# A change to a kernel

A Trainium2 kernel in raw Bass. Each change is traced through the code before it is run; then its result is given, and at the end why.

## The inputs

From the reference program:

~~~python
D_MODEL = 1024
BATCH = 1
SEQ = 256
DEPTH = 1
ATTN_HEAD_DIM = 64
ATTN_HEADS = D_MODEL // ATTN_HEAD_DIM
ATTN_KV_HEADS = ATTN_HEADS // 4
ATTN_GROUP = ATTN_HEADS // ATTN_KV_HEADS
WINDOW = 128
MLSTM_HEADS = 8
MLSTM_V_DIM = D_MODEL // MLSTM_HEADS
MLSTM_QK_DIM = MLSTM_V_DIM // 2
MLSTM_CHUNK = 64
CONV_WIDTH = 4
GATE_SOFTCAP = 15.0
D_FF = ((8 * D_MODEL // 3 + 127) // 128) * 128
FFN_RESIDUAL_WEIGHT = 0.5
NORM_EPS = 1e-6
SZ_AQ = ATTN_HEADS * ATTN_HEAD_DIM
SZ_AK = ATTN_KV_HEADS * ATTN_HEAD_DIM
SZ_AV = ATTN_KV_HEADS * ATTN_HEAD_DIM
SZ_MQ = MLSTM_HEADS * MLSTM_QK_DIM
SZ_MK = MLSTM_HEADS * MLSTM_QK_DIM
SZ_MV = MLSTM_HEADS * MLSTM_V_DIM
SZ_MO = MLSTM_HEADS * MLSTM_V_DIM
SZ_MI = MLSTM_HEADS
SZ_MF = MLSTM_HEADS
SZ_GATES = 2 * D_MODEL
F_OFFSET = SPLIT_POINTS[7]
IN_WIDTH = SPLIT_POINTS[8] + SZ_GATES
MEM_TOKENS = 256
EPS = 1e-6
GLA_HEADS = 4
GLA_DK = 64
GLA_DV = 128
GLA_GATE_RANK = 16
GLA_GATE_NORM = 16.0
GLA_CHUNK = 64
MLA_HEADS = 8
MLA_V = 64
def setup_inputs(seed=0):
    out = dict(first_inputs(seed))
    for name, value in second_inputs(seed + 1).items():
        if name != "x":
            out[name + "_2"] = value
    return out
def setup_inputs(seed=0):
    import zlib
    import numpy as np
    out = dict(_drawn_inputs(seed))
    spreads = {}
    factors = {'attn_sinks': 7.427,
     'mlstm_head_norm': 2.941,
     'norm_mix_2': 3.087,
     'gla_gate_b_2': 2.87,
     'gla_out_norm_2': 7.546,
     'mla_q_a_norm_2': 8.0,
     'mla_kv_a_norm_2': 8.0,
     'mla_q_norm_2': 8.0,
     'mla_k_norm_2': 8.0,
     'norm_xa_2': 8.0,
     'norm_mem_2': 8.0,
     'xa_q_norm_2': 8.0,
     'xa_k_norm_2': 8.0,
     'norm_ffn_2': 13.47,
     'ffn_conv_b_2': 18.749}
    for name, (base, spread) in spreads.items():
        noise = np.random.default_rng([zlib.crc32(name.encode()), seed]).standard_normal(out[name].shape)
        drawn = base * np.exp(spread * noise) if base else spread * noise
        out[name] = __import__('jax').numpy.asarray(drawn.astype(out[name].dtype))
    for name, factor in factors.items():
        out[name] = (out[name] * factor).astype(out[name].dtype)
    return out
~~~

## The kernel

This version passes the check below. Parts that the changes do not touch are left out, as marked.

~~~python
import numpy as np
import concourse.bass as bass
from concourse import mybir
from contextlib import ExitStack
P = 128
T = 256
TB = T // P
D = 1024
DC = D // P
FF = 2816
FC = FF // P
FP = FC // 2
# ... lines 13 to 15 left out
EPS = 1e-6
NEG = -1.0e30
C_ID, C_ONE = 0, 128
# ... lines 19 to 31 left out
STAGES = [("f1u", 22, 22), ("f1d", 8, 4), ("wq", 4, 4), ("wkv", 2, 2), ("wmqk", 4, 4), ("wmv", 4, 4),
          ("wmo", 4, 4), ("wg", 8, 8), ("pa", 4, 4), ("pm", 4, 4), ("wo", 4, 4), ("f2u", 22, 22), ("f2d", 8, 4),
          ("w2", 2, 2), ("ukv", 1, 0), ("uq", 1, 4), ("gg", 6, 6), ("xk", 2, 2),
# ... lines 35 to 41 left out
def shared_signals():
    kinds = [
        ("norm", ("hi", "lo"), (4, 4), [(f"n{k}", 1) for k in (1, 2, 3, 5, 6, 8)]),
        ("norm", ("sq", "ps", "ss"), (4, 3, 1), [(f"n{k}", 1) for k in (2, 3, 5, 6, 8)]),
        ("norm", ("sd", "rs"), (1, 1), [(f"n{k}", 1) for k in (1, 2, 3, 5, 8)]),
        ("norm", ("rc", "sp"), (1, 1), [(f"n{k}", 1) for k in (1, 2, 5)]),
        ("norm", ("hs",), (1,), [(f"n{k}", 1) for k in (3, 8)]),
        ("softmax", ("mx", "ex", "sc", "tp", "pt", "pv", "yo"), (4, 4, 1, 1, 1, 1, 1), [("at", 8), ("ml", 4), ("xa", 2)]),
        ("ff", ("hh", "hl", "si", "sr"), (1, 1, 1, 1), [("f1u", FP), ("f2u", FP), ("f3u", FP)]),
    ]
    found = {}
    for kind, signals, each, stages in kinds:
        for sig, n in zip(signals, each):
            base = 0
            for st, units in stages:
                found[f"{st}_{sig}"] = (f"{kind}_{sig}", base)
                base += n * units
    chains = {
        "mixer2_dve": [("e7", 1), ("mem_lo", 4), ("kpe", 1), ("la_lo", 1), ("rho2", 1), ("kv_e", 1), ("kv_rd", 1), ("akv", 1),
                       ("rho7", 1), ("k_ss", 4), ("k_ms", 1), ("gl_zr", 1), ("eq", 1), ("kt", 1), ("qt", 1), ("gl_cum", 2),
                       ("gl_d", 1), ("q_ss", 4), ("q_ms", 1), ("gl_am", 2), ("gl_S", 3), ("gl_ss", 2), ("gl_ms", 1),
                       ("gl_y", 2), ("e6", 1), ("xq_y", 2), ("xf_ms", 1)],
# ... lines 64 to 70 stand in the diff
    for sem, order in chains.items():
        base = 0
        for sig, n in order:
            found[sig] = (sem, base)
            base += n
    return found
SHARED = shared_signals()
WIDE = ("n3", "n8")
MIX = 20
def shape_constants():
    c = np.zeros((P, C_ALL), np.float32)
    i = np.arange(P)
    c[i, C_ID + i] = 1
    c[:, C_ONE:C_ONE + P] = 1
    q, k = i[:, None], i[None, :]
    c[:, C_PREV:C_PREV + P] = np.where(k > q, 0, NEG)
    c[:, C_OWN:C_OWN + P] = np.where(k <= q, 0, NEG)
    c[:, C_OWN2:C_OWN2 + P] = np.where(k <= q, 0, NEG)
    c[:, C_RESET:C_RESET + T] = np.arange(T) % 64 != 0
    c[:, C_GLA:C_GLA + P] = (q // 64 == k // 64) & (q <= k)
    for h in range(8):
        c[:, C_HOT + h * 8 + h] = 1
    c[:, C_INV:C_INV + 16] = np.float32(10000.0) ** (-np.arange(16).astype(np.float32) / np.float32(16))
    c[:, C_EPS] = EPS
    return c
def build(nc, A, consts, out):
    f32, f32r, i32 = mybir.dt.float32, mybir.dt.float32r, mybir.dt.int32
    ALU, ACT = mybir.AluOpType, mybir.ActivationFunctionType
    MUL, ADD, SUB, MAX, MIN = ALU.mult, ALU.add, ALU.subtract, ALU.max, ALU.min
    SLAB0, ACC0, SLABS = first_numbers()
    ctx = ExitStack()
    with ctx:
# ... lines 103 to 105 left out
        def S(name):
            name = SHARED.get(name, (name, 0))[0]
            if name not in sems:
                sems[name] = ctx.enter_context(nc.semaphore("s_" + name))
            return sems[name]
        def signal(name, count):
            return S(name), SHARED.get(name, (name, 0))[1] + count
# ... lines 113 to 118 left out
        xn = sb("xn", [P, DC, T])
# ... lines 120 to 139 left out
        vv = sb("vv", [P, 4])
# ... lines 141 to 236 left out
                cqh = sb("cqh", [P, 3, T], f32r, scope=s1)
# ... lines 238 to 263 left out
        Q = [ctx.enter_context(nc.psum_tensor(f"part{i}", [P, 512], f32)) for i in range(6)]
        ident = cst[:, C_ID:C_ID + P]
        ones = cst[:, C_ONE:C_ONE + P]
# ... lines 267 to 279 left out
        w0 = xn
# ... lines 281 to 285 left out
        ytok = xn[:, :, :].rearrange("p c t -> p (c t)").rearrange("p (b f) -> p b f", b=TB)
        xtok = ytok
        qsq = xn[:, :, :].rearrange("p (j c) t -> p j (c t)", c=2)
# ... lines 289 to 303 left out
        def acc_freed(eng, n, i=0):
            eng.wait_ge(*signal(f"acc_free{n % 2}", n // 2 + 1 + i))
# ... lines 306 to 322 left out
        EXTRA = {SLAB0["w2"]: "pe", SLAB0["uq"]: "uq", SLAB0["ukv"]: "ukv"}
# ... lines 324 to 328 left out
        def parts(kind, t, slot):
# ... lines 330 to 336 left out
            if kind == "uq":
                return [(w[:, 0:768], r[:, 0:768]), (w[:, 768:1536], r[:, 768:1536])]
            return [(w[:, 0:512], r[:, 0:512]), (w[:, 512:1024], r[:, 512:1024])]
        def split_hi(act, s, i=0, only=None):
            if s >= SLABS:
                return
            loaded(act, s, i)
            if s == VALUES:
                act.wait_ge(*signal("gates_in", 16))
            slot = s % 2
            if s in EXTRA:
                slab_used(act, s - 2)
                todo = parts(EXTRA[s], wh, slot)
                for n, (d, r) in enumerate(todo):
                    ins = nc.scalar.activation(d, r, ACT.Copy)
                ins.then_inc(S("w_hi"), 2)
                return
            nk, nw = shape_of(s)
            for half, (a, b) in enumerate(halves(nk)):
                if only is not None and half != only:
                    continue
                if s >= 2:
                    slab_used(act, s - 2, i, half if shape_of(s - 2) == (nk, nw) and s - 2 not in EXTRA else 1)
                nc.scalar.activation(wh[:, slot, a * nw:b * nw], raw[:, slot, a * nw:b * nw],
                                     ACT.Copy).then_inc(S("w_hi"), 1)
        def split_lo(dve, s, i=0, only=None):
            if s >= SLABS:
                return
            slot = s % 2
            if s in EXTRA:
                dve.wait_ge(*signal("w_hi", 2 * s + 2))
                for (d, r), (h, _) in zip(parts(EXTRA[s], wl, slot), parts(EXTRA[s], wh, slot)):
                    ins = nc.vector.tensor_tensor(d, r, f(h), SUB)
                ins.then_inc(S("w_lo"), 2)
                return
            nk, nw = shape_of(s)
            for half, (a, b) in enumerate(halves(nk)):
                if only is not None and half != only:
                    continue
                dve.wait_ge(*signal("w_hi", 2 * s + half + 1 + 4 * i))
                nc.vector.tensor_tensor(wl[:, slot, a * nw:b * nw], raw[:, slot, a * nw:b * nw],
                                        f(wh[:, slot, a * nw:b * nw]), SUB).then_inc(S("w_lo"), 1)
        block = ctx.enter_context(nc.Block())
        @block.sync
        def _(sp):
# ... lines 382 to 392 left out
            def load(s, i, src, kind=None):
# ... lines 394 to 398 left out
                elif kind == "uq":
                    d = raw[:, s % 2, 0:1536].rearrange("p (k c) -> p k c", k=2)
                elif kind == "ukv":
# ... lines 402 to 498 left out
            s0 = SLAB0["w2"]
# ... lines 500 to 502 left out
            load(SLAB0["uq"], 0, A["mla_w_uq_2"][0].rearrange("(k p) c -> p k c", p=P), "uq")
            for k, c in enumerate((J_V, J_K, J_Q, J_V + 256, J_OG, J_OG + 256)):
                load(SLAB0["gg"] + k, 0, win2[:, :, c:c + 256])
            kv = A["xa_w_kv_2"][0].rearrange("(k p) c -> p k c", p=P)
            many("xk", kv, 0)
            many("wo2", A["w_out_2"][0].rearrange("(k p) c -> p k c", p=P), 0)
            many("xq", A["xa_w_q_2"][0].rearrange("(k p) c -> p k c", p=P), 0)
            many("xv", kv, 512)
            xow = A["xa_w_o_2"][0].rearrange("(k p) c -> p k c", p=P)
            for k in range(2):
                load(SLAB0["xo"] + k, 0, xow[:, :, k * 512:(k + 1) * 512])
            feed_forward("f3u", "f3d", A["ffn_w_gate_2"][0], A["ffn_w_up_2"][0], A["ffn_w_down_2"][0])
            rows_out = out[0].rearrange("(b p) c -> p b c", p=P)
            for q in range(3):
                c = slice(q * 256, (q + 1) * 256)
                acc_freed(sp, ACC0["f3d"] + q)
                sp.dma_start(rows_out[:, :, c], xtok[:, :, c]).then_inc(S("stored"), 16)
            for b in range(TB):
                sp.wait_ge(*signal("res", b + 1))
                sp.dma_start(rows_out[:, b, 768:D], xtok[:, b, 768:D]).then_inc(S("stored"), 16)
            sp.wait_ge(*signal("stored", 16 * 5))
        @block.tensor
        def _(pe):
            mm = nc.tensor.matmul
            def normed_input(st):
# ... lines 528 to 544 stand in the diff
            def norm_spread(st):
                pe.wait_ge(*signal(st + "_rc", 1))
                last = 4 if st == "n5" else 2
                for n in range(last):
                    ins = mm(Q[0][:, n * P:(n + 1) * P], rcol[:, n:n + 1].broadcast_to([P, P]), ident,
                             start=n == 0, stop=n == last - 1, skip_group_check=True)
                ins.then_inc(S(st + "_sp"), 1)
            def rows_of_x():
                acc_freed(pe, ACC0["xo"] + 2)
                acc_freed(pe, ACC0["xo"] + 3)
                for b in range(TB):
                    for g in range(2):
                        for c in range(4):
                            ins = nc.tensor.transpose(Q[1 + 2 * b + g][:, c * P:(c + 1) * P],
                                                      xT[:, 4 * g + c, b * P:(b + 1) * P], ident)
                        ins.then_inc(S("res_ps"), 1)
            def two_transposes(bank):
                if bank is Q[4]:
                    pe.wait_ge(*signal("g1_ok", 1))
                nc.tensor.transpose(bank[:, 0:124], ident[0:124, :], ident[0:124, 0:124])
                nc.tensor.transpose(bank[:, P:P + 120], ident[0:120, :], ident[0:120, 0:120])
            def late(st):
                if st == "n8":
                    return lambda k: k == 6 and (rows_of_x(), norm_spread(st))
                return lambda k: k == 6 and norm_spread(st)
            def open_acc(n, i=0):
                if n >= 2:
                    acc_freed(pe, n - 2, i)
            def product(s, i, nk, n, xh, xl, k0=0, first=True, last=True, tokens=False,
                        before=None, width=P, part=None, used=(1, 1), nw=256, c0=0):
                o, slot = L[n % 2], s % 2
                for half, (ka, kb) in enumerate(halves(nk)):
# ... lines 577 to 579 left out
                    for k in range(ka, kb):
                        if before is not None:
                            before(k)
                        for m in range(2):
# ... lines 584 to 596 left out
                            for q, (a, b) in enumerate(three):
                                ins = mm(dst, a, b, start=st and q == 0, stop=en_ and q == 2, skip_group_check=True)
                    if used[half]:
                        ins.then_inc(S("w_used"), used[half])
            def opening(name, st, xh, xl, extra=None):
# ... lines 602 to 604 left out
                if st == "n1":
                    product(s + 1, 0, 8, n + 1, xh, xl, before=lambda k: (k == 4 and norm_spread(st), k == 6 and two_transposes(Q[4])))
# ... lines 607 to 623 left out
            def last_columns(s, n):
                banks = (L[n % 2], Q[5])
                for r in range(2):
                    slot = (s + r) % 2
                    for half, (ka, kb) in enumerate(halves(11)):
# ... lines 629 to 632 left out
                        for k, m in order:
                            c, t = slice(k * 256, (k + 1) * 256), slice(m * P, (m + 1) * P)
                            xa, xb = hh[:, 11 * r + k, t], hl[:, 11 * r + k, t]
                            for q, (a, b) in enumerate(((xa, wh[:, slot, c]), (xb, wh[:, slot, c]), (xa, wl[:, slot, c]))):
                                ins = mm(banks[m][:, 0:T], a, b, start=r + k + q == 0, stop=r == 1 and k == 10 and q == 2,
                                         skip_group_check=True)
# ... lines 639 to 664 left out
            def attention(st, units, scores, prob, probT, values, outputs):
                def do_scores(u):
                    if u >= 1:
                        pe.wait_ge(*signal(st + "_mx", 4 * u))
                    for hh_ in range(4):
                        q, k = scores(u, hh_)
                        w = k.shape[1]
                        ins = mm(Q[hh_ % 2][:, (hh_ // 2) * 256:(hh_ // 2) * 256 + w], q, k,
                                 start=True, stop=True, skip_group_check=True)
# ... lines 674 to 683 left out
                def do_outputs(u):
# ... lines 685 to 688 left out
                    for lo, hi, o0, hs in outputs:
                        for b in range(units[u]):
# ... lines 691 to 693 left out
                            ins = mm(bank[lo:hi, o0:o0 + P * len(hs)], v, x, start=b == 0 and o0 == 0,
                                     stop=b == units[u] - 1, skip_group_check=True)
# ... lines 696 to 700 left out
            def turning(n):
                for _ in range(n):
                    mm(Q[0][:, 0:P], ident, ident, start=True, stop=True, skip_group_check=True)
# ... lines 704 to 736 left out
            for half, (ka, kb) in enumerate(halves(8)):
                lo_ready(pe, VALUES, 0, half)
                for k in range(ka, kb):
                    c = slice(k * GW, (k + 1) * GW)
                    for m in range(2):
                        t = slice(m * P, (m + 1) * P)
                        mm(banks[m][:, 0:GW], ah[:, k, t], wh[:, slot, c], start=k == 0, stop=False, skip_group_check=True)
                        mm(banks[m][:, 0:GW], al[:, k, t], wh[:, slot, c], start=False, stop=False, skip_group_check=True)
                        ins = mm(banks[m][:, 0:GW], ah[:, k, t], wl[:, slot, c], start=False, stop=k == 7, skip_group_check=True)
                ins.then_inc(S("w_used"), 1)
            def gate_rows():
                acc_freed(pe, ACC0["wkv"] + 1)
# ... lines 749 to 769 left out
            def m_scores(h):
                p0 = 64 * (h % 2)
                bank = Q[h % 6]
                for b in range(TB):
                    ks = qk[p0:p0 + 64, 4 + h // 2, b * P:(b + 1) * P]
                    qs = qk[p0:p0 + 64, h // 2, b * P:T]
                    ins = mm(bank[:, b * 256:b * 256 + T - b * P], ks, qs, start=b == 0, stop=True, skip_group_check=True)
# ... lines 777 to 788 left out
            def m_numerators(g):
# ... lines 790 to 792 left out
                for n, h in enumerate(M_HEADS[g]):
                    first, second = numer(g, 0)[:, n, :], numer(g, 1)[:, n, :]
                    mm(first, w0[:, h, 0:P], mv[:, 0, h, :], start=n == 0, stop=True, skip_group_check=True)
                    mm(second, w0[:, h, P:T], mv[:, 0, h, :], start=n == 0, stop=False, skip_group_check=True)
                    ins = mm(second, w1[:, h, :], mv[:, 1, h, :], start=False, stop=True, skip_group_check=True)
# ... lines 798 to 839 left out
            def memory_in(q, r):
                if (q, r) == (0, 1):
                    pe.wait_ge(*signal("mem_in", 16))
                    transpose_in(memraw, "mem_ps", Q[2:6])
            feed_forward("f2u", "f2d", "n3", between=memory_in)
            def key_sums():
                pe.wait_ge(*signal("la_sq", 1))
                for b in range(TB):
                    mm(Q[1][:, b:b + 1], sq[:, 2, b * P:(b + 1) * P], ones[:, 0:1], start=b == 0, stop=True,
                       skip_group_check=True)
                pe.wait_ge(*signal("kpe", 1))
                for b in range(TB):
                    ins = nc.tensor.transpose(Q[1][:, 64 + 32 * b:96 + 32 * b], kr[32:64, b * P:(b + 1) * P],
                                              cst[32:64, C_ID + 32:C_ID + 64])
                ins.then_inc(S("kv_ps"), 1)
            def query_sums():
                pe.wait_ge(*signal("kv_rd", 1))
                acc_freed(pe, ACC0["w2"] + 1)
                for c in range(2):
                    for b in range(TB):
                        ins = mm(Q[1][:, 2 + b:3 + b], sq[:, 3, c * T + b * P:c * T + (b + 1) * P], ones[:, 0:1],
                                 start=c + b == 0, stop=c == 1, skip_group_check=True)
                ins.then_inc(S("qs_ps"), 1)
            def gate_logits():
                acc_freed(pe, ACC0["w2"])
                for c in range(2):
                    ins = mm(Q[0][:, c * T:(c + 1) * T], w2g[0:16, c * P:(c + 1) * P], alr,
                             start=c == 0, stop=True, skip_group_check=True)
                ins.then_inc(S("gl_z"), 1)
# ... lines 869 to 883 stand in the diff
            lo_ready(pe, s, 0, 1)
            for j in range(4):
                t, w = slice((j % 2) * P, (j % 2 + 1) * P), slice((j // 2) * 512, (j // 2 + 1) * 512)
                mm(Q[2 + j][:, :], cqh[:, 2, t], wh[:, s % 2, w], start=True, stop=False)
                mm(Q[2 + j][:, :], cql[:, 2, t], wh[:, s % 2, w], start=False, stop=False)
                ins = mm(Q[2 + j][:, :], cqh[:, 2, t], wl[:, s % 2, w], start=False, stop=True)
                if j < 3:
                    ins.then_inc(S("uk_ps"), 1)
# ... lines 892 to 901 stand in the diff
                    w = slice(k * 768 + (j // 2) * 384, k * 768 + (j // 2 + 1) * 384)
                    mm(dst, cqh[:, k, t], wh[:, s % 2, w], start=k == 0, stop=False)
                    mm(dst, cql[:, k, t], wh[:, s % 2, w], start=False, stop=False)
                    ins = mm(dst, cqh[:, k, t], wl[:, s % 2, w], start=False, stop=k == 1)
                if j < 3:
                    ins.then_inc(S("uq_ps"), 1)
                else:
                    ins.then_inc(S("w_used"), 2)
            HEAD_BANKS = (Q[0], Q[1], Q[4], Q[5], Q[2], Q[3], Q[4], Q[5])
            def head_transposes(i):
                b, g = i // 2 % 2, i // 4
                if i >= 6:
                    pe.wait_ge(*signal("kq_in", i - 3))
                for h in range(4):
                    c = (4 * g + h) * 96
                    ins = nc.tensor.transpose(HEAD_BANKS[i][0:96, h * P:(h + 1) * P], (qt if i % 2 else kt)[:, b, c:c + 96], ident)
                ins.then_inc(S("kq_T"), 1)
            def ml_scores(u):
                g, blk = u // 2, u % 2
                pe.wait_ge(*signal("kq_in", 8 if g else 2 + 2 * blk))
                if u >= 1:
                    pe.wait_ge(*signal("ml_pt", u))
                for h in range(4):
                    ins = mm(Q[h % 2][:, (h // 2) * 256:(h // 2) * 256 + (blk + 1) * P],
                             qh[0:96, 4 * g + h, blk * P:(blk + 1) * P], kh[0:96, 4 * g + h, 0:(blk + 1) * P],
                             start=True, stop=True, skip_group_check=True)
# ... lines 928 to 934 left out
            def ml_outputs(u):
# ... lines 936 to 938 left out
                for h in range(4):
                    c = (4 * g + h) * 64
                    for b in range(blk + 1):
                        ins = mm(Q[4][:, h * 64:(h + 1) * 64], probT2[:, b, h * P:(h + 1) * P], vm[:, b, c:c + 64],
                                 start=h + b == 0, stop=b == blk, skip_group_check=True)
                ins.then_inc(S("ml_pv"), 1)
            def gl_scores():
                acc_freed(pe, ACC0["gg"] + 1)
# ... lines 947 to 951 left out
                acc_freed(pe, ACC0["gg"] + 2)
                for c in range(2):
                    for b in range(TB):
                        for e in range(2):
                            p0 = 64 * e
                            t = slice(b * P, (b + 1) * P)
                            ins = mm(Q[2 + e][:, c * 256 + b * P:c * 256 + (b + 1) * P], ki[p0:p0 + 64, c, t], qd[p0:p0 + 64, c, t],
                                     start=c == 0 and b == 0, stop=True, skip_group_check=True)
                ins.then_inc(S("gl_att"), 1)
            def gl_increment(k):
                if k == 0:
                    pe.wait_ge(*signal("gl_ketok", 1))
                    acc_freed(pe, ACC0["gg"])
                    acc_freed(pe, ACC0["gg"] + 3)
# ... lines 966 to 969 left out
                for c in range(2):
                    ins = mm(bank[:, c * 256:(c + 1) * 256], ketok[p0:p0 + 64, k // 2, c * P:(c + 1) * P],
                             gv[p0:p0 + 64, k // 2, c * 256:(c + 1) * 256], start=c == 0, stop=True, skip_group_check=True)
                ins.then_inc(S("gl_dS"), 1)
            def gl_outputs():
                pe.wait_ge(*signal("gl_S", 3))
                for e in range(2):
                    bank, p0 = (Q[5], Q[2])[e], 64 * e
                    for b in range(TB):
                        for c in range(2):
                            o, h = b * 256 + c * P, 2 * c + e
                            mm(bank[:, o:o + P], att[:, e, c * 256 + b * P:c * 256 + (b + 1) * P], gv[:, b, h * P:(h + 1) * P],
                               start=b + c == 0, stop=False, skip_group_check=True)
                    for k in range(1, 4):
                        r0 = 64 * (k % 2)
                        for c in range(2):
                            o = k // 2 * 256 + c * P
                            ins = mm(bank[r0:r0 + 64, o:o + P], qd[p0:p0 + 64, c, k * 64:(k + 1) * 64],
                                     stt_[p0:p0 + 64, k - 1, c, :], start=False, stop=True, skip_group_check=True)
# ... lines 989 to 1060 left out
            def xq_sums(r):
                acc_freed(pe, ACC0["xq"] + r)
                if r == 0:
                    pe.wait_ge(*signal("e6", 1))
                for c in range(2):
                    for b in range(TB):
                        h = 2 * r + c
                        ins = mm(Q[1][:, b * 4 + h:b * 4 + h + 1], sq[:, 2 + r, c * T + b * P:c * T + (b + 1) * P], ones[:, 0:1],
                                 start=r + c + b == 0, stop=True, skip_group_check=True)
                ins.then_inc(S("xq_ss"), 1)
            def xa_scores(u):
# ... lines 1072 to 1074 left out
                for h in range(4):
                    ins = mm(Q[2 + 2 * u + h // 2][:, (h % 2) * 256:(h % 2 + 1) * 256], xqt[:, h, u * P:(u + 1) * P], xkf[:, h, :],
                             start=True, stop=True, skip_group_check=True)
# ... lines 1078 to 1084 left out
            def xa_outputs(u, pair):
                pe.wait_ge(*signal("xa_pt", u + 1))
                acc_freed(pe, ACC0["xv"] + pair)
                for c in range(2):
                    h = 2 * pair + c
                    for b in range(TB):
                        ins = mm(Q[pair][:, u * 256 + c * P:u * 256 + (c + 1) * P], (probT2, probT3)[u][:, b, h * P:(h + 1) * P],
                                 xv[:, b, h * P:(h + 1) * P], start=u + c + b == 0, stop=b == 1, skip_group_check=True)
# ... lines 1093 to 1129 left out
        def _(act):
            A_ = nc.scalar.activation
            def norm_part(st, g, ready, j, src=xT, xh=ah):
# ... lines 1133 to 1137 left out
                if st == "n5":
                    for c in (2 * j, 2 * j + 1):
                        ins = A_(xn[:, c, :], src[:, c, :], ACT.Square, scale=col(V_FIN32 + c))
# ... lines 1141 to 1150 left out
            def norm_root(st):
                if st == "n5":
                    act.wait_ge(*signal("n5_v", 1))
                    A_(root[:, 0:4], vv[:, 0:4], ACT.Sqrt).then_inc(S(st + "_sd"), 1)
                elif st in WIDE:
                    act.wait_ge(*signal(st + "_ss", 1))
                    A_(std[:, 0:T], Q[0][:, 0:T], ACT.Sqrt, bias=eps).then_inc(S(st + "_sd"), 1)
                else:
                    act.wait_ge(*signal(st + "_ss", 1))
                    A_(root[:, 0:2], Q[0][:, T:T + 2], ACT.Sqrt, bias=eps).then_inc(S(st + "_sd"), 1)
            def from_accs(name):
                n = ACC0[name]
                return lambda e, j: acc_freed(e, n + j)
            def stage_loop(name, nslabs, evac, st=None):
                s, n = SLAB0[name], ACC0[name]
                def body(i, last):
                    for r in range(2):
# ... lines 1168 to 1171 left out
                        if st is not None and isinstance(i, int) and i == 0 and r == 1:
                            norm_root(st)
# ... lines 1174 to 1177 left out
            def feed_forward(up, down, st, conv=False, part=None, between=None):
                s, n = SLAB0[up], ACC0[up]
                def body(i, last):
# ... lines 1181 to 1184 left out
                    if isinstance(i, int) and i == 0 and st != "n1":
                        norm_root(st)
# ... lines 1187 to 1189 left out
                    else:
                        acc_freed(act, n, i)
# ... lines 1192 to 1196 left out
                    acc_freed(act, n + 1, i)
# ... lines 1198 to 1237 left out
            A_(root[:, 2:4], ones[:, 0:2], ACT.Sqrt).then_inc(S("roots"), 1)
# ... lines 1239 to 1252 left out
            for b in range(TB):
                if b:
                    act.wait_ge(*signal("x_sq", b))
                A_(stmp[:, :, :].rearrange("p a t -> p (a t)"), xraw[:, b, :], ACT.Square, scale=1.0 / 32,
                   accum_out=vv[:, b:b + 1]).then_inc(S("x_sq"), 1)
# ... lines 1258 to 1260 left out
            A_(root[:, 0:2], vv[:, 0:2], ACT.Sqrt, bias=vv[:, 2:3]).then_inc(S("n1_sd"), 1)
# ... lines 1262 to 1275 left out
            def with_gains(e, j):
                acc_freed(e, ACC0["f1d"] + j)
# ... lines 1278 to 1281 left out
            def sigmoid(m):
                name, v, dst, k = ("wmo", V_BMO, sigo, m - 8) if m < 12 else ("wg", V_BG, gate, m - 12)
                acc_freed(act, ACC0[name] + k)
# ... lines 1285 to 1302 left out
            for m in range(MIX):
# ... lines 1304 to 1322 left out
                elif m == 8:
                    act.wait_ge(*signal("m_colr", 1))
                    A_(ecol[:, :, :], cols[:, 1, :, :], ACT.Exp).then_inc(S("m_en"), 1)
                elif m == 16:
# ... lines 1327 to 1330 left out
                elif m == 17:
# ... lines 1332 to 1334 left out
                elif m == 19:
# ... lines 1336 to 1345 left out
            for j in range(4):
                act.wait_ge(*signal("mo_y", j + 1))
                A_(pairs(bh, j), pairs(xn, j), ACT.Copy).then_inc(S("mo_hi"), 1)
# ... lines 1349 to 1352 left out
                act.wait_ge(*signal("mg", k + 1))
                A_(pairs(ch, k), mgs[:, :], ACT.Copy).then_inc(S("mg_hi"), 1)
            updating("wo", lambda j: norm_part("n3", V_FFN2, from_accs("wo"), j))
            def memory_hi(q):
                if q == 0:
                    act.wait_ge(*signal("mem_in", 16))
                    for b in range(TB):
                        if b:
                            act.wait_ge(*signal("mem_sq", b))
                        A_(stmp[:, :, :].rearrange("p a t -> p (a t)"), memraw[:, b, :], ACT.Square, scale=1.0 / 32,
                           accum_out=ms7[:, b:b + 1]).then_inc(S("mem_sq"), 1)
                elif q < 3:
                    for j in (2 * q - 2, 2 * q - 1):
                        act.wait_ge(*signal("mem_ps", j + 1))
                        for c in range(2):
                            ins = A_(mo[:, 2 * j + c, :], Q[2 + j][:, c * T:(c + 1) * T], ACT.Copy, scale=col(V_MEM + 2 * j + c))
                        ins.then_inc(S("mem_hi"), 1)
            feed_forward("f2u", "f2d", "n3", part=lambda j: norm_part("n5", V_MIX2, from_accs("f2d"), j), between=memory_hi)
            s, n = SLAB0["w2"], ACC0["w2"]
            split_hi(act, s + 1)
            slab_used(act, s)
            A_(cqh[:, 2, :], L[n % 2][:, 0:T], ACT.Copy, scale=col(V_KVA))
# ... lines 1375 to 1395 stand in the diff
                else:
                    slab_used(act, SLAB0["ukv"])
                A_(sq[:, j // 2, j % 2 * 256:j % 2 * 256 + 256].rearrange("p (h e) -> p h e", h=4), by_head(Q[2 + j][:, :], 4)[:, :, 0:64],
                   ACT.Square).then_inc(S("k_sq"), 1)
            def query_squares(j):
                if j < 3:
                    act.wait_ge(*signal("uq_ps", j + 1))
                else:
                    slab_used(act, SLAB0["uq"])
                A_(qsq[:, j, 0:384], L[(ACC0["uq"] + j) % 2][:, 0:384], ACT.Square).then_inc(S("q_sq"), 1)
            def values_in(j):
                b, g = j % 2, j // 2
                A_(by_head(vm[:, b, g * 256:(g + 1) * 256], 4), by_head(Q[2 + j][:, :], 4)[:, :, 64:P], ACT.Copy,
                   scale=akv[:, b:b + 1]).then_inc(S("vm"), 1)
            def heads_in(i):
                b, g = i // 2 % 2, i // 4
                act.wait_ge(*signal("kq_T", i + 1))
                bank = (Q[0], Q[1], Q[4], Q[5], Q[2], Q[3], Q[4], Q[5])[i]
                x = by_head(bank[0:96, :], 4)
                if i % 2:
                    ins = A_(qh[0:96, 4 * g:4 * g + 4, b * P:(b + 1) * P], x, ACT.Copy)
                else:
# ... lines 1418 to 1492 left out
            acc_freed(act, ACC0["gg"] + 4)
# ... lines 1494 to 1501 left out
            def xk_squares(r):
                acc_freed(act, ACC0["xk"] + r)
# ... lines 1504 to 1590 left out
        def _(dve):
            V = nc.vector
            steps = [0]
            def link(ins, n=1):
                ins.then_inc(S("dve_step"), 1)
                steps[0] += 1
                dve.wait_ge(*signal("dve_step", steps[0]))
# ... lines 1598 to 1640 left out
            def feed_forward(up, down, st, conv=False, low=None, between=None):
                s, n = SLAB0[up], ACC0[up]
                def body(i, last):
# ... lines 1644 to 1654 left out
                    if conv:
                        for j in range(3):
                            for m in range(2):
                                w = vec[:, bass.ds(V_FCW + j * FC + m + i * 2, 1)]
                                o, x = gcv[:, m * T:(m + 1) * T], gpad[:, m, j:j + T]
                                if j == 0:
                                    if m == 0:
                                        acc_freed(dve, n, i)
# ... lines 1663 to 1669 left out
                    elif not isinstance(i, int) or i > 0:
# ... lines 1671 to 1726 left out
            def attention(st, units, prob, scale, mask, yout, sink=None):
# ... lines 1728 to 1741 left out
                def divide(u):
                    w = units[u] * P
                    dve.wait_ge(*signal(st + "_ex", 4 * u + 4))
                    if sink:
                        dve.wait_ge(*signal(st + "_se", u + 1))
                        link(V.tensor_tensor(rsm[:, u % 2, :], rsm[:, u % 2, :], rs2[:, u % 2, :], ADD))
                    link(V.reciprocal(rin[:, u % 2, :], rsm[:, u % 2, :]))
# ... lines 1749 to 1755 left out
            V.memset(vv[:, 2:3], EPS).then_inc(S("first_eps"), 1)
# ... lines 1757 to 1771 left out
            def narrow_inputs(q):
# ... lines 1773 to 1776 left out
                link(V.tensor_copy(vec[:, P:P + VEC1], Q[4][:, P:P + VEC1]))
                V.tensor_scalar(vec[:, V_FIN32:V_FIN32 + 8], vec[:, V_FINAL:V_FINAL + 8], 1.0 / 32, None, MUL).then_inc(S("gains"), 1)
                link(V.tensor_tensor(vec[:, V_MIX2:V_MIX2 + 8], vec[:, V_MIX2:V_MIX2 + 8], vec[:, V_FINAL:V_FINAL + 8], MUL))
# ... lines 1780 to 1790 left out
                link(V.tensor_copy(posf[:, :], posi[:, :]))
                link(V.tensor_tensor(ang[:, :, :], across(posf[:, :], 16),
                                     cst[:, C_INV:C_INV + 16].rearrange("p (a c) -> p a c", a=1).broadcast_to([P, TB, 16]), MUL))
                link(V.tensor_scalar(turn[:, :, :], ang[:, :, :], float(1 / TWO_PI), MAGIC, MUL, ADD))
                link(V.tensor_scalar(turn[:, :, :], turn[:, :, :], MAGIC, None, SUB))
                for c in (c1, c2, c3):
                    link(V.scalar_tensor_tensor(ang[:, :, :], turn[:, :, :], -c, ang[:, :, :], MUL, ADD))
                link(V.tensor_scalar(quarter[:, :, :], ang[:, :, :], float(np.pi / 2), None, ADD))
                link(V.tensor_scalar(tmpr[:, :, :], quarter[:, :, :], float(np.pi), TWO_PI, ALU.is_gt, MUL))
                link(V.tensor_tensor(quarter[:, :, :], quarter[:, :, :], tmpr[:, :, :], SUB))
# ... lines 1801 to 1806 left out
            def with_bias(name, dst, v):
                def evac(i, r):
                    k = 2 * i + r
                    scaled_out(name, k, dst(k))
                    acc_freed(dve, ACC0[name] + k)
# ... lines 1812 to 1827 left out
            acc_freed(dve, n)
# ... lines 1829 to 1874 left out
            def m_gates():
                dve.wait_ge(*signal("m_e", 2))
                link(V.tensor_tensor_scan(Gc[:, :], cst[0:8, C_ONE:C_ONE + 1].broadcast_to([8, T]), lse[:, :], 0.0, MUL, ADD))
# ... lines 1878 to 1888 left out
            def m_sums(g):
# ... lines 1890 to 1897 left out
                link(ins)
                for b in range(TB):
                    ins = V.tensor_tensor(dcol[:, b, heads], dcol[:, b, heads], numer(g, b)[:, :, P], MAX)
                link(ins)
# ... lines 1902 to 1904 left out
                link(ins)
            def m_normed():
                dve.wait_ge(*signal("m_sd", 1))
                link(V.reciprocal(ssm[:, :, :], ssm[:, :, :]))
# ... lines 1909 to 1914 left out
            def m_gated():
                for j in range(4):
                    dve.wait_ge(*signal("mo_T", j + 1))
                    for c in range(2):
                        h = 2 * j + c
                        ins = V.scalar_tensor_tensor(xn[:, h, :], Q[j][:, c * T:(c + 1) * T], col(V_HEAD + h), sigo[:, h, :], MUL, MUL)
                    ins.then_inc(S("mo_y"), 1)
            s_mix = SLAB0["wmqk"]
            for m in range(MIX):
# ... lines 1924 to 1935 left out
                elif m < 8:
# ... lines 1937 to 1942 left out
                elif m == 6:
# ... lines 1944 to 1946 left out
                elif 8 <= m < 16:
                    conv(m - 8)
                elif m == 17:
                    for h in range(6):
                        m_weighted(h)
                elif m == 18:
# ... lines 1953 to 1955 left out
                elif m == 19:
# ... lines 1957 to 1964 left out
            link(V.scalar_tensor_tensor(dcol[:, :, :], dcol[:, :, :], P * EPS, dcol[:, :, :], MUL, MUL))
# ... lines 1966 to 1973 left out
            lows("mo", xn, bh, bl, 4)
# ... lines 1975 to 1977 left out
            acc_freed(dve, ACC0["pa"] + 2)
            acc_freed(dve, ACC0["pa"] + 3)
            for k in range(4):
                s, n = SLAB0["pm"] + k, ACC0["pm"] + k
                split_lo(dve, s + 1)
                slab_used(dve, s)
                V.tensor_tensor(mgb[:, :], L[n % 2][:, :], pairs(gate, 4 + k), MUL).then_inc(free_sem(n), 1)
                acc_freed(dve, n)
                V.tensor_tensor(mgs[:, :], mgb[:, :], pairs(gate, k), ADD).then_inc(S("mg"), 1)
                dve.wait_ge(*signal("mg_hi", k + 1))
                V.tensor_tensor(pairs(cl, k), mgs[:, :], f(pairs(ch, k)), SUB).then_inc(S("mg_lo"), 1)
            updating("wo", add_to_x("wo", SLAB0["wo"], ACC0["wo"]), lambda j: norm_low("n3", V_FFN2, j))
            def memory_lo(q):
                if q == 0:
                    dve.wait_ge(*signal("mem_sq", 2))
                    V.tensor_scalar(e7[:, :], ms7[:, 0:2], EPS, EPS, ADD, MUL).then_inc(S("e7"), 1)
                elif q < 3:
                    for j in (2 * q - 2, 2 * q - 1):
                        dve.wait_ge(*signal("mem_hi", j + 1))
                        for c in range(2):
                            k = 2 * j + c
                            ins = V.scalar_tensor_tensor(mlo[:, k, :], Q[2 + j][:, c * T:(c + 1) * T], col(V_MEM + k), f(mo[:, k, :]), MUL, SUB)
                        ins.then_inc(S("mem_lo"), 1)
# ... lines 2001 to 2020 stand in the diff
                            gk32[:, :].rearrange("p (a e) -> p a e", a=1).broadcast_to([P, TB, 32]), MUL).then_inc(S("kv_rd"), 1)
            dve.wait_ge(*signal("kv_rd", 1))
            dve.wait_ge(*signal("kv_e", 1))
            dve.wait_ge(*signal("rho2", 1))
            dve.wait_ge(*signal("sines", 1))
            V.reciprocal(a2[:, :], e2[:, :])
            V.tensor_tensor(pen[:, :], pe2[:, :], rho2[:, :], MUL)
            V.tensor_tensor(ktmp[:, :, 0:16], kpt[:, :, 16:32], sinT[:, :, 0:16], MUL)
            link(V.tensor_tensor(ktmp[:, :, 16:32], kpt[:, :, 0:16], sinT[:, :, 16:32], MUL))
            link(V.tensor_tensor(kpt[:, :, :], kpt[:, :, :], cosT[:, :, :], MUL))
            link(V.tensor_tensor(kpt[:, :, :], kpt[:, :, :], ktmp[:, :, :], ADD))
            dve.wait_ge(*signal("n5_sp", 1))
            V.tensor_copy(rstd[:, 0:T], Q[0][:, 0:T]).then_inc(S("n5_rs"), 1)
            V.tensor_copy(std[:, 0:T], Q[0][:, T:512])
            dve.wait_ge(*signal("n5_rs", 1))
            V.tensor_tensor(alr, L[n % 2][0:16, T:512], rstd[0:16, 0:T], MUL).then_inc(free_sem(n), 1)
            dve.wait_ge(*signal("kv_sd", 1))
# ... lines 2038 to 2049 stand in the diff
                dve.wait_ge(*signal("k_sq", j + 1))
                sums(ssk[:, j % 2, j // 2 * 4:j // 2 * 4 + 4], sq[:, j // 2, j % 2 * 256:j % 2 * 256 + 256], 4).then_inc(S("k_ss"), 1)
            dve.wait_ge(*signal("k_ss", 4))
            for b in range(TB):
                ins = V.tensor_scalar(ssk[:, b, :], ssk[:, b, :], a2[:, b:b + 1], pen[:, b:b + 1], MUL, ADD)
            ins.then_inc(S("k_ms"), 1)
            dve.wait_ge(*signal("gl_z", 1))
            for c in range(2):
                ins = V.tensor_scalar(zg[:, c * T:(c + 1) * T], Q[0][:, c * T:(c + 1) * T], col(V_GATEB + c), None, ADD)
            ins.then_inc(S("gl_zr"), 1)
            def query_in(j):
                b, g, n = j % 2, j // 2, ACC0["uq"] + j
                dve.wait_ge(*signal("q_sq", j + 1))
                V.tensor_tensor(by_head(qt[:, b, g * 384:(g + 1) * 384], 4), by_head(L[n % 2][:, 0:384], 4),
                                gq96[:, :].rearrange("p (a e) -> p a e", a=1).broadcast_to([P, 4, 96]), MUL).then_inc(free_sem(n), 1)
            g0, n0 = SLAB0["gg"], ACC0["gg"]
            query_in(0)
            split_lo(dve, g0, only=0)
            query_in(1)
            split_lo(dve, g0, only=1)
            query_in(2)
            dve.wait_ge(*signal("qs_ps", 1))
            link(V.scalar_tensor_tensor(eq[:, :], vv[:, 0:2], EPS, Q[1][:, 2:4], MUL, ADD))
            V.tensor_scalar(eq[:, :], eq[:, :], 96 * EPS, None, MUL).then_inc(S("eq"), 1)
            query_in(3)
            dve.wait_ge(*signal("k_sd", 1))
            link(V.reciprocal(rk[:, :, :], rk[:, :, :]))
# ... lines 2077 to 2079 left out
            link(ins)
# ... lines 2081 to 2088 left out
            acc_freed(dve, ACC0["uq"] + 2)
            acc_freed(dve, ACC0["uq"] + 3)
# ... lines 2091 to 2095 left out
            link(V.tensor_tensor(tr[:, :, :, 16:32], q8[:, :, :, 64:80], by_token(sinT, 16, 32), MUL))
            link(V.tensor_tensor(q8[:, :, :, 64:96], q8[:, :, :, 64:96], by_token(cosT, 0, 32), MUL))
# ... lines 2098 to 2100 left out
            link(V.scalar_tensor_tensor(zg[:, :], zg[:, :], 0.0, lg[:, :], MIN, SUB))
# ... lines 2102 to 2117 left out
            link(V.reciprocal(nF[:, :, :], nF[:, :, :]))
            link(V.tensor_scalar(nF[:, :, :], nF[:, :, :], -1.0, None, MUL))
# ... lines 2120 to 2130 left out
            def ml_leave(u):
                g, blk = u // 2, u % 2
                dve.wait_ge(*signal("ml_ex", 4 * u + 4))
                link(V.reciprocal(rin[:, u % 2, :], rsm[:, u % 2, :]))
# ... lines 2135 to 2173 left out
            def gl_gated():
                dve.wait_ge(*signal("gl_sd", 1))
                dve.wait_ge(*signal("sog", 1))
                link(V.reciprocal(grs[:, :, :], grs[:, :, :]))
# ... lines 2178 to 2184 left out
            def xk_sums(r):
                dve.wait_ge(*signal("xk_sq", r + 1))
                link(sums(xss[:, r, :], sq[:, 2 + r, :], 4))
                V.scalar_tensor_tensor(xss[:, r, :].rearrange("p (b h) -> p b h", b=TB), xss[:, r, :].rearrange("p (b h) -> p b h", b=TB),
                                       1.0 / P, across(e7[:, :], 2), MUL, ADD).then_inc(S("xk_ms"), 1)
            def xk_scaled(r):
                dve.wait_ge(*signal("xk_sd", r + 1))
                link(V.reciprocal(rxk[:, r, :], rxk[:, r, :]))
# ... lines 2193 to 2271 left out
            def xa_leave(pair):
                if pair == 0:
                    dve.wait_ge(*signal("xa_ex", 8))
                    link(V.reciprocal(rin[:, :, :], rsm[:, :, :]))
# ... lines 2276 to 2283 left out
            V.tensor_scalar(e6[:, :], Q[0][:, T:T + 2], EPS, P * EPS, ADD, MUL).then_inc(S("e6"), 1)
# ... lines 2285 to 2293 left out
            link(V.reciprocal(nF3[:, :, :], nF3[:, :, :]))
            link(V.tensor_scalar(nF3[:, :, :], nF3[:, :, :], -1.0, None, MUL))
# ... lines 2296 to 2324 left out
        def _(pool):
            G = nc.gpsimd
            def norm_pairs(st):
                for j in range(1, 4):
# ... lines 2329 to 2332 left out
                    if st == "n5":
                        if j > 1:
                            pool.wait_ge(*signal("n5_ps2", j - 1))
                        G.tensor_tensor(pairs(xn, 0), pairs(xn, 0), pairs(xn, j), ADD).then_inc(S("n5_ps2"), 1)
# ... lines 2337 to 2349 left out
            def m_exponents(part):
                if part == 0:
                    pool.wait_ge(*signal("rows_in", 16))
                    pool.wait_ge(*signal("m_colr", 1))
                    acc_freed(pool, ACC0["wmv"] + 3)
# ... lines 2355 to 2376 left out
            norm_pairs("n5")
            pool.wait_ge(*signal("n5_ss", 1))
# ... lines 2379 to 2402 left out
~~~

## The check

Each version is built for the chip and then run in the instruction-level simulator with its race detector on. The run must end, and the outputs must be finite and agree with the reference within bounds. A version can fail by a data race, a semaphore race, a deadlock, NaN or inf, wrong values, a read of memory that it has not written, or a refusal by the build. The simulator fills memory that was never written with NaN and refuses most reads of bytes that still belong to an earlier tile. The race detector takes semaphore waits and drains, with what follows from them, as order. Queue order serves between TensorE's matmuls and transposes, except in the row-tile case below; on another engine it does not order a compute instruction's write after an earlier compute instruction's read, whatever the distance. It also counts as data races, when nothing orders them, two engines on one PSUM bank and 32-partition quadrant, reads included; two matmuls from different row tiles of one tiling mode into one bank and quadrant; and two Pool instructions in which different Q7 cores both read or both write the same 16 partitions, the cores being counted from each operand's start partition. A wait on an engine's compute instruction covers its earlier compute instructions. Most reads of SBUF or PSUM bytes last written under another tensor's name are refused, padding included.

## Change 1, to the kernel above

~~~diff
--- before.py
+++ after.py
@@ -64,7 +64,7 @@
         "mixer2_act": [("mem_sq", 2), ("mem_hi", 4), ("la_sq", 1), ("mem_sd", 1), ("kpe_sq", 1), ("kv_sd", 1), ("lq_sq", 1),
                        ("k_sq", 4), ("q_sq", 4), ("k_sd", 1), ("gl_l", 3), ("q_sd", 1), ("gl_e", 3), ("gl_ketok", 1),
                        ("sog", 1), ("gl_sq", 2), ("gl_sd", 1), ("xf_sd", 1)],
-        "mixer2_pe": [("mem_ps", 4), ("kv_ps", 1), ("uk_ps", 3), ("gl_z", 1), ("qs_ps", 1), ("uq_ps", 3), ("kq_T", 8),
+        "mixer2_pe": [("mem_ps", 4), ("kv_ps", 1), ("uk_ps", 3), ("gl_z", 1), ("uq_ps", 3), ("kq_T", 8),
                       ("gl_keT", 1), ("gl_att", 1), ("gl_dS", 3), ("gl_o", 2), ("go_T", 2), ("lo_T", 2), ("xq_ss", 2),
                       ("xo_T", 2)],
     }
@@ -528,17 +528,20 @@
                 return lambda k: k % 2 == 0 and pe.wait_ge(*signal(st + "_lo", k // 2 + 1))
             def norm_sums(st):
                 pe.wait_ge(*signal(st + "_ps", 3))
-                if st == "n5":
-                    pe.wait_ge(*signal("n5_ps2", 3))
                 for c in range(2):
                     for b in range(TB):
                         t = slice(c * T + b * P, c * T + (b + 1) * P)
                         ins = mm(Q[0][:, T + b:T + b + 1], sq[:, 0, t], ones[:, 0:1],
                                  start=c + b == 0, stop=c == 1, skip_group_check=True)
-                        if st == "n5":
-                            ins = mm(Q[0][:, T + 2 + b:T + 3 + b], xn[:, c, b * P:(b + 1) * P], ones[:, 0:1],
-                                     start=False, stop=c == 1, skip_group_check=True)
-                ins.then_inc(S(st + "_ss"), 1)
+                if st != "n5":
+                    ins.then_inc(S(st + "_ss"), 1)
+            def gained_sums():
+                pe.wait_ge(*signal("n5_ps2", 3))
+                for c in range(2):
+                    for b in range(TB):
+                        ins = mm(Q[0][:, T + 2 + b:T + 3 + b], xn[:, c, b * P:(b + 1) * P], ones[:, 0:1],
+                                 start=False, stop=c == 1, skip_group_check=True)
+                ins.then_inc(S("n5_ss"), 1)
             def norm_everywhere(st):
                 pe.wait_ge(*signal(st + "_hs", 1))
                 mm(Q[0][:, 0:T], ones, sq[:, 0, 0:T], start=True, stop=True).then_inc(S(st + "_ss"), 1)
@@ -869,15 +872,16 @@
             def latent_hook(k):
                 if k == 1:
                     norm_sums("n5")
-                elif k == 4:
+                elif k == 3:
                     key_sums()
-                elif k == 6:
-                    norm_spread("n5")
+                elif k == 5:
+                    gained_sums()
             s, n = SLAB0["w2"], ACC0["w2"]
             open_acc(n)
             product(s, 0, 8, n, ah, al, before=normed_input("n5"), width=64)
             open_acc(n + 1)
             product(s + 1, 0, 8, n + 1, ah, al, before=latent_hook)
+            norm_spread("n5")
             s = SLAB0["ukv"]
             pe.wait_ge(*signal("la_lo", 1))
             pe.wait_ge(*signal("mem_lo", 4))
@@ -892,10 +896,12 @@
                 else:
                     ins.then_inc(S("w_used"), 2)
             gate_logits()
-            query_sums()
             s, n = SLAB0["uq"], ACC0["uq"]
             lo_ready(pe, s, 0, 1)
+            acc_freed(pe, ACC0["w2"] + 1)
             for j in range(4):
+                if j == 2:
+                    query_sums()
                 open_acc(n + j)
                 t, dst = slice((j % 2) * P, (j % 2 + 1) * P), L[(n + j) % 2][:, 0:384]
                 for k in range(2):
@@ -1375,21 +1381,21 @@
             act.wait_ge(*signal("n5_ps", 3))
             A_(sq[:, 2, 0:T], L[n % 2][:, 0:T], ACT.Square, scale=P ** -0.5).then_inc(S("la_sq"), 1)
             split_hi(act, s + 2)
-            norm_root("n5")
             act.wait_ge(*signal("mem_sq", 2))
             A_(ms7[:, 2:4], ms7[:, 0:2], ACT.Sqrt, bias=eps).then_inc(S("mem_sd"), 1)
             act.wait_ge(*signal("kv_ps", 1))
             for b in range(TB):
                 ins = A_(ktmp[:, b, :], Q[1][:, 64 + 32 * b:96 + 32 * b], ACT.Square, accum_out=pe2[:, b:b + 1])
             ins.then_inc(S("kpe_sq"), 1)
+            norm_root("n5")
             act.wait_ge(*signal("kv_e", 1))
             A_(rt2[:, :], e2[:, :], ACT.Sqrt).then_inc(S("kv_sd"), 1)
+            split_hi(act, SLAB0["uq"])
             slab_used(act, s + 1)
             n += 1
             for c in range(2):
                 A_(cqh[:, c, :], L[n % 2][:, c * T:(c + 1) * T], ACT.Copy, scale=col(V_QA + c))
             A_(sq[:, 3, :], L[n % 2][:, :], ACT.Square, scale=1.0 / 16).then_inc(S("lq_sq"), 1)
-            split_hi(act, SLAB0["uq"])
             def key_squares(j):
                 if j < 3:
                     act.wait_ge(*signal("uk_ps", j + 1))
@@ -2001,20 +2007,20 @@
             feed_forward("f2u", "f2d", "n3", low=lambda j: norm_low("n5", V_MIX2, j), between=memory_lo)
             s, n = SLAB0["w2"], ACC0["w2"]
             split_lo(dve, s + 1)
-            dve.wait_ge(*signal("n5_ss", 1))
-            link(V.tensor_scalar(vv[:, 2:4], Q[0][:, T:T + 2], EPS, None, ADD))
-            V.scalar_tensor_tensor(vv[:, 0:2], vv[:, 2:4], EPS, Q[0][:, T + 2:T + 4], MUL, ADD).then_inc(S("n5_v"), 1)
             slab_used(dve, s)
             dve.wait_ge(*signal("la_sq", 1))
             V.tensor_copy(kr[32:64, :], L[n % 2][32:64, T:512]).then_inc(S("kpe"), 1)
             V.scalar_tensor_tensor(cql[:, 2, :], L[n % 2][:, 0:T], col(V_KVA), f(cqh[:, 2, :]), MUL, SUB).then_inc(S("la_lo"), 1)
+            split_lo(dve, s + 2)
+            dve.wait_ge(*signal("n5_ss", 1))
+            link(V.tensor_scalar(vv[:, 2:4], Q[0][:, T:T + 2], EPS, None, ADD))
+            V.scalar_tensor_tensor(vv[:, 0:2], vv[:, 2:4], EPS, Q[0][:, T + 2:T + 4], MUL, ADD).then_inc(S("n5_v"), 1)
             dve.wait_ge(*signal("n5_sd", 1))
             V.reciprocal(rcol[:, 0:4], root[:, 0:4]).then_inc(S("n5_rc"), 1)
             dve.wait_ge(*signal("n5_v", 1))
             V.tensor_scalar(ev64[:, :], vv[:, 0:2], 64 * EPS, None, MUL)
             dve.wait_ge(*signal("n5_rc", 1))
             V.tensor_tensor(rho2[:, :], rcol[:, 0:2], rcol[:, 0:2], MUL).then_inc(S("rho2"), 1)
-            split_lo(dve, s + 2)
             dve.wait_ge(*signal("kpe_sq", 1))
             V.scalar_tensor_tensor(e2[:, :], vv[:, 0:2], EPS, Q[1][:, 0:2], MUL, ADD).then_inc(S("kv_e"), 1)
             V.tensor_tensor(kpt[:, :, :], Q[1][:, 64:128].rearrange("p (b e) -> p b e", b=TB),
@@ -2038,12 +2044,12 @@
             V.reciprocal(akv[:, :], rt2[:, :]).then_inc(S("akv"), 1)
             dve.wait_ge(*signal("mem_sd", 1))
             V.reciprocal(ms7[:, 2:4], ms7[:, 2:4]).then_inc(S("rho7"), 1)
+            split_lo(dve, SLAB0["uq"])
             dve.wait_ge(*signal("lq_sq", 1))
             n += 1
             for c in range(2):
                 ins = V.scalar_tensor_tensor(cql[:, c, :], L[n % 2][:, c * T:(c + 1) * T], col(V_QA + c), f(cqh[:, c, :]), MUL, SUB)
             ins.then_inc(free_sem(n), 1)
-            split_lo(dve, SLAB0["uq"])
             def sums(dst, src, n):
                 return V.tensor_reduce(dst, by_head(src, n), axis=mybir.AxisListType.X, op=ADD)
             for j in range(4):
~~~

### Trace

1. The hunks in order.
 - a. `mixer2_pe` loses `("qs_ps", 1)`. `qs_ps` becomes a semaphore of its own, and `uq_ps` and everything after it move down by one.
 - b. `norm_sums` loses the n5 matmuls. A new `gained_sums` does them into `Q[0][:, T+2:T+4]` and increments `n5_ss`.
 - c. `latent_hook`: `key_sums` moves from k 4 to 3, `gained_sums` goes at k 5, and `norm_spread("n5")` moves after the product of slab s+1.
 - d. uq: `query_sums` moves from before the loop to j == 2, and `acc_freed(pe, ACC0["w2"] + 1)` is added before the loop.
 - e. Scalar: `norm_root("n5")` moves after `kpe_sq`, and `split_hi(uq)` before the cqh copies.
 - f. Vector: the `n5_ss`/`n5_v` block moves after `la_lo` and `split_lo(s + 2)`. `split_lo` of ukv comes earlier.
 - g. Vector: `split_lo(uq)` moves before the `lq_sq` wait.

2. Shared counter on the PE. The bases are now mem_ps 0, kv_ps 4, uk_ps 5, gl_z 8, uq_ps 9, kq_T 12. Increments run in PE code order: mem_ps to 4, `key_sums` to 5, three uk_ps to 8, `gate_logits` to 9, then j = 0, 1, 2 to 10, 11, 12. `query_sums` falls between uq_ps 2 and 3, but it now goes to `S("qs_ps")`, which `SHARED.get(name, (name, 0))` makes separate with base 0. The Vector wait `signal("qs_ps", 1)` gets value 1. Had it stayed in the chain the counts would have been off; they agree. One more semaphore is allocated; the total of names cannot be formed from the printed lines, and the skill's limit is 256.

3. Shared counters on the other engines. Scalar mixer2_act order after the change: la_sq, mem_sd, kpe_sq, kv_sd, lq_sq, the listed order. `n5_sd` belongs to norm_sd, so its move past kpe_sq matters to no base. Vector mixer2_dve: kpe, la_lo, rho2, kv_e, kv_rd, akv, rho7, the listed order; `n5_v` is not in the chain. `w_hi` and `w_lo` keep slab order s+1, s+2 (ukv), s+3 (uq). All match.

4. Does splitting the n5 sums spoil accumulation in Q[0]? `norm_sums` starts with `start=c + b == 0` at column T, clearing the bits of the whole bank on all quadrants. Columns T, T+1 accumulate over c. At k 5, `gained_sums` has `start=False`: c = 0 meets clear bits in T+2, T+3 and overwrites, c = 1 adds. Between k 1 and k 5 the PE writes only Q[1] (`key_sums`) and the L banks. No other start touches Q[0]; the values are the same.

5. Does `n5_ss` still cover both sums? It sits on the last `gained_sums` matmul, and the Trainium skill (TensorE) says matmuls complete in program order. Inputs: `n5_ps` 3 is awaited for sq, and `n5_ps2` 3 for xn inside `gained_sums`. The Vector reads of `Q[0][:, T:T+4]` follow `n5_ss`. The next PE write of Q[0] is `norm_spread`, behind `n5_rc`, which the Vector issues after those reads and after `n5_sd`, itself behind `n5_v`. No bank overlap.

6. Is there a cycle through the new order? PE at k 3 waits la_sq and kpe. Scalar gives la_sq after `slab_used(act, s)` and `n5_ps`. Vector gives kpe after `split_lo(s+1)`, slab s and la_sq, with no `n5_ss` in front any more. With the old Vector order, `n5_ss` at k 5 behind `key_sums` at k 3 would have locked; the moved block removes that.
 Then PE raises kv_ps and goes on to k 5, whose wait is Pool's `n5_ps2`. Pool's printed `n5_ss` wait comes after `norm_pairs("n5")`, so Pool does not need `n5_ss` first.

7. Continuing: Vector `split_lo(s+2)` waits w_hi of ukv; Scalar does that split right after la_sq, behind slab s, already used. Vector then waits `n5_ss` (k 5) and raises n5_v. Scalar does mem_sd, kpe_sq (kv_ps, k 3), then `norm_root` (n5_v), and only then waits `kv_e`. Vector takes n5_sd, raises n5_rc and rho2, takes kpe_sq, raises kv_e and kv_rd. PE finishes slab s+1 without these and waits n5_rc in `norm_spread`; Vector waits n5_sp later. Every edge points backward.

8. Scalar `split_hi(uq)` earlier: uq is s+3, so `slab_used(act, s - 2)` inside it awaits s+1, the very wait that follows it. wh of that slot is free after the second w2 product. The Vector split waits `w_hi`, thereby following that slab use, so wl is free too. The product of s+1 needs neither kv_sd nor uq. Vector reaches `split_lo(uq)` after akv and rho7; Scalar has passed both kv_sd and mem_sd by its own earlier steps. No lock.

9. With `split_lo(uq)` before the cql writes, does `lo_ready(pe, s, 0, 1)` still imply cql[:, 0:2]? It does not. The added `acc_freed(pe, ACC0["w2"] + 1)` waits the `free_sem(n)` on the last cql instruction, which follows lq_sq and so cqh and `sq[:, 3]` as well. The uq matmuls at j 0 are therefore ordered after their operands.

10. `query_sums` at j 2: it waits kv_rd and that free, then writes Q[1][:, 2:4]. The Vector's Q[1] reads end at kv_rd, the Scalar's at kpe_sq, which precedes it. Is `sq[:, 3]` overwritten in the delay? `key_squares` writes `sq[:, j // 2]`, planes 0 and 1; `query_squares` writes qsq, a view of xn. Closed.
 xn is read by `gained_sums`; query squares follow uq_ps, later on the PE.

11. Does the delayed qs_ps lock Vector and PE? Vector runs query_in(0), (1), (2) and then waits qs_ps. query_in(2) needs q_sq 3, from uq_ps 3, after j 2, which already contains `query_sums`. PE at j 2 needs query_in(0) through `open_acc`, and j 3 needs query_in(1). `eq` is raised before query_in(3). No cycle.

12. Does losing the early `n5_ss` wait expose the Vector writes to kr and cql[:, 2]? Both still follow `slab_used(dve, s)` and la_sq, which carries `n5_ps` 3. Their readers are the later `key_sums` and ukv matmuls. vv[:, 0:4] is written under the same link and n5_v as before; ktmp and pe2 keep kpe_sq. Row tiles: `key_sums` transposes and query sums share Q[1] but kv_rd separates them; `gate_logits` on Q[0] waits the w2 free, after the Vector has copied `norm_spread`'s result.

13. No fault stands. The riskiest new access is the uq matmul reading cql after its low split moved ahead of the cql writes; `acc_freed(pe, ACC0["w2"] + 1)` closes it. What remains open is the semaphore total and Pool's left-out lines. The forecast is a pass.

Verdict before the run: it passes the check (chance of passing: 88 in 100).

### Result

The version passed the check. It also gave the right result on a Trainium2 chip.

## Why change 1 passed

A near version failed with a data race:

~~~text
RaceCondition: Single-core race (core 0)
READ(cqh) without proper synchronization with prior op WRITE(cqh) which is Activation instruction #443, but this READ is only synchronized with Activation instructions through #442.
Prior Instruction I-7361 : ACT Activation wait:S[s_w_used]>=200 out=[dt.float32r@cqh_set:[[768, 128], [1, 256]]] in=[dt.float32@acc1_set:[[512, 128], [1, 256]], 0, dt.float32@vec_set+117:[[256, 128], [1, 1]], 0] func=ActivationFunctionType.Copy 
[cut]
~~~

From that version to this one:

~~~diff
--- before.py
+++ after.py
@@ -899,4 +899,5 @@
             s, n = SLAB0["uq"], ACC0["uq"]
             lo_ready(pe, s, 0, 1)
+            acc_freed(pe, ACC0["w2"] + 1)
             for j in range(4):
                 if j == 2:
~~~

The weak place is the first uq product. Its matmuls read `cqh[:, k, t]` and `cql[:, k, t]`, but `lo_ready(pe, s, 0, 1)` vouches only for the uq weights. In the kernel before the change `split_hi(act, SLAB0["uq"])` and `split_lo(dve, SLAB0["uq"])` came after those writes, and `query_sums()`, with its `acc_freed(pe, ACC0["w2"] + 1)`, stood before the loop. The change moves both splits ahead of the writes and `query_sums()` to `j == 2`. `open_acc(n + j)` at j 0 awaits only accumulator w2 + 0; w2 + 1 is awaited at j 1.

The added `acc_freed(pe, ACC0["w2"] + 1)` waits for the increment on the last cql write. That write follows `lq_sq`, hence both cqh copies.

The near version lacks only this line. The message names the write: an ACT Copy from `acc1_set` into the first 256 columns of `cqh_set`, instruction #443, with the read ordered only through #442. The reader's instruction is not printed; it is likely a uq matmul at j 0, and #442 likely the last uq weight split. The rule, from the check and the message: another engine's read of what a compute instruction wrote needs a path of waits that starts at the write itself, at a later compute instruction of its engine, or at a drain of that engine behind the write. A wait met by an earlier ACT instruction does not cover a later one.

The trace in hindsight. The forecast was right. Step 9 decided it: it asked whether `lo_ready(pe, s, 0, 1)` still implies the activations, answered no, and closed on the added wait; the near version's race confirms that for cqh. The bases 0, 4, 5, 8, 9, 12 in step 2 recount correctly, as does uq at s+3 in step 8. Step 6 rested partly on left-out Pool lines, and step 13 left the semaphore total open; the pass settles both for this build.

To carry over. When a weight split is moved ahead of the activation writes it used to follow, check whether the matmul's wait on the weights was also its only order after those activations, and test the first trip, before a later accumulator wait supplies that order.
